# A change to a kernel

A Trainium2 kernel in Tile for eight cores. Each change is traced through the code before it is run; then its result is given, and at the end why.

## The inputs

From the reference program:

~~~python
D_MODEL = 2048
BATCH = 1
SEQ = 256
DEPTH = 2
PLE_DIM = 256
N_MIXERS = 2
RET_HEADS = 8
RET_QK_DIM = D_MODEL // RET_HEADS
RET_V_DIM = 2 * D_MODEL // RET_HEADS
RET_PROJ = 2 * RET_HEADS * RET_QK_DIM + 2 * RET_HEADS * RET_V_DIM
RET_CHUNK = 128
ROPE_BASE = 10000.0
POOL_WIDTH = 2 * D_MODEL
POOL_WINDOWS = (2, 4, 8, 16)
POOL_GROUPS = len(POOL_WINDOWS)
POOL_GROUP_DIM = POOL_WIDTH // POOL_GROUPS
N_RET_LAYERS = (DEPTH + 1) // 2
N_POOL_LAYERS = DEPTH // 2
NORM_EPS = 1e-6
GN_EPS = 1e-5
kernel_name = "retnet_pool_interleaved_hybrid"
_drawn_inputs = setup_float32
def setup_float32(seed: int = 0) -> dict:
    key = jax.random.key(0)
    ks = jax.random.split(key, 16)
    nrm = jax.random.normal
    f32 = jnp.float32
    x = nrm(ks[0], (BATCH, SEQ, D_MODEL), f32)
    p = nrm(ks[1], (DEPTH, BATCH, SEQ, PLE_DIM), f32)
    ret_norm = 1.0 + 0.02 * nrm(ks[2], (N_RET_LAYERS, D_MODEL), f32)
    ret_w_in = nrm(ks[3], (N_RET_LAYERS, D_MODEL, RET_PROJ), f32) * D_MODEL ** -0.5
    ret_w_out = nrm(ks[4], (N_RET_LAYERS, RET_HEADS * RET_V_DIM, D_MODEL), f32) * (RET_HEADS * RET_V_DIM) ** -0.5
    pool_norm = 1.0 + 0.02 * nrm(ks[5], (N_POOL_LAYERS, D_MODEL), f32)
    pool_w_in = nrm(ks[6], (N_POOL_LAYERS, D_MODEL, 2 * POOL_WIDTH), f32) * D_MODEL ** -0.5
    pool_w_group = nrm(ks[7], (N_POOL_LAYERS, POOL_GROUPS, POOL_GROUP_DIM, POOL_GROUP_DIM), f32) * POOL_GROUP_DIM ** -0.5
    pool_scale = 1.0 + 0.1 * nrm(ks[8], (N_POOL_LAYERS, POOL_WIDTH), f32)
    pool_w_out = nrm(ks[9], (N_POOL_LAYERS, POOL_WIDTH, D_MODEL), f32) * POOL_WIDTH ** -0.5
    ple_norm = 1.0 + 0.02 * nrm(ks[10], (DEPTH, D_MODEL), f32)
    ple_w_gate = nrm(ks[11], (DEPTH, D_MODEL, D_MODEL), f32) * D_MODEL ** -0.5
    ple_w_proj = nrm(ks[12], (DEPTH, PLE_DIM, D_MODEL), f32) * PLE_DIM ** -0.5
    final_norm = 1.0 + 0.02 * nrm(ks[13], (D_MODEL,), f32)
    return {"x": x, "p": p, "ret_norm": ret_norm, "ret_w_in": ret_w_in, "ret_w_out": ret_w_out,
            "pool_norm": pool_norm, "pool_w_in": pool_w_in, "pool_w_group": pool_w_group,
            "pool_scale": pool_scale, "pool_w_out": pool_w_out, "ple_norm": ple_norm,
            "ple_w_gate": ple_w_gate, "ple_w_proj": ple_w_proj, "final_norm": final_norm}
def setup_float32(seed=0):
    import zlib
    import numpy as np
    out = dict(_drawn_inputs(seed))
    spreads = {}
    factors = {'ret_norm': 2.847, 'pool_norm': 5.36, 'ple_norm': 50.847, 'final_norm': 7.686}
    for name, (base, spread) in spreads.items():
        noise = np.random.default_rng([zlib.crc32(name.encode()), seed]).standard_normal(out[name].shape)
        drawn = base * np.exp(spread * noise) if base else spread * noise
        out[name] = __import__('jax').numpy.asarray(drawn.astype(out[name].dtype))
    for name, factor in factors.items():
        out[name] = (out[name] * factor).astype(out[name].dtype)
    return out
def setup_inputs():
    return {k: jnp.asarray(v).astype(jnp.bfloat16) for k, v in setup_float32(0).items()}
~~~

## The kernel

This version passes the check below.

~~~python
import numpy as np
import ml_dtypes
import concourse.bass as bass
import concourse.tile as tile
from concourse import mybir
from concourse.libnrt import ArmIdentity
from concourse.replica_groups import get_dma_mask_from_physical
BF = mybir.dt.bfloat16
F32 = mybir.dt.float32
ALU = mybir.AluOpType
ACTF = mybir.ActivationFunctionType
P = 128
D = 2048
S = 256
DK = 256
DV = 512
HEADS = 8
NEPS = 1e-6
GEPS = 1e-5
WINDOWS = (2, 4, 8, 16)
DEPTH = 4
ALL8 = ("core_a", "core_b", "hbm")
GROUPS = [list(range(8))]
ARMS = [ArmIdentity(i, n=128) for i in range(128)]
LOG = {a.logical: i for i, a in enumerate(ARMS)}
PAS = {a.logical: a.pa for a in ARMS}
def input_shard_spec():
    return {
        "ret_w_out": (None, None, ALL8),
        "pool_norm": (None, ALL8),
        "pool_w_group": (None, ("core_a", "core_b"), None, "hbm"),
        "pool_scale": (None, ALL8),
        "pool_w_out": (None, None, ALL8),
        "ple_norm": (None, ALL8),
        "ple_w_gate": (None, None, ALL8),
        "ple_w_proj": (None, None, ALL8),
        "final_norm": (ALL8,),
    }
def _rope_tables():
    freq = 10000.0 ** (-np.linspace(0.0, 1.0, DK // 2, dtype=np.float32))
    ang = freq.astype(np.float32)[:, None] * np.arange(S, dtype=np.float32)[None, :]
    cs = np.stack([np.cos(ang.astype(np.float64)), np.sin(ang.astype(np.float64))], axis=1)
    return np.ascontiguousarray(cs.astype(ml_dtypes.bfloat16))
def _decay_tables():
    h = np.arange(HEADS, dtype=np.float64)
    lg = np.log1p(-(2.0 ** (-5.0 - h)))
    j = np.arange(P)[:, None]
    i = np.arange(P)[None, :]
    d0 = (i - j).astype(np.float64)
    diag = np.where(d0 >= 0, np.exp(np.maximum(d0, 0)[None] * lg[:, None, None]), 0.0)
    off = np.exp((d0 + P)[None] * lg[:, None, None])
    t = np.stack([diag, off], axis=2) * DK ** -0.5
    return np.ascontiguousarray(t.astype(ml_dtypes.bfloat16))
def _pool_tables():
    out = np.zeros((4, P, 3, P), np.float64)
    s = np.arange(P)[:, None]
    t = np.arange(P)[None, :]
    for g, w in enumerate(WINDOWS):
        inside = (s <= t) & (s > t - w)
        eye = np.eye(P)
        out[g, :, 0] = inside / np.minimum(t + 1, w) - eye
        out[g, :, 1] = inside / w - eye
        out[g, :, 2] = (s > t + P - w) / w
    return np.ascontiguousarray(out.astype(ml_dtypes.bfloat16))
class Stream:
    def __init__(self):
        self.now = 0.0
        self.jobs = []
        self.n = 0
    def later(self, delay, fn):
        self.n += 1
        self.jobs.append((self.now + delay, self.n, fn))
        self.jobs.sort()
    def step(self, ns):
        self.now += ns
        while self.jobs and self.jobs[0][0] <= self.now:
            self.jobs.pop(0)[2]()
    def flush(self):
        while self.jobs:
            t, _, fn = self.jobs.pop(0)
            self.now = max(self.now, t)
            fn()
def kernel(tc, ins, outs):
    nc = tc.nc
    out = outs[0]
    rope_c = nc.inline_tensor(_rope_tables(), name="rope_c")
    decay_c = nc.inline_tensor(_decay_tables(), name="decay_c")
    pool_c = nc.inline_tensor(_pool_tables(), name="pool_c")
    ET = mybir.EngineType
    with (
        tc.sbuf_pool(name="sb", bufs=1) as sb,
        tc.psum_pool(name="ps", bufs=1) as ps,
        tc.manual_schedule(engines={ET.PE, ET.SP, ET.Activation, ET.DVE, ET.Pool}),
    ):
        def T(shape, dt=BF, name=None, tag=None, bufs=1):
            return sb.tile(shape, dt, name=name, tag=tag or name, bufs=bufs)
        mmn = [0]
        def mmps(shape):
            mmn[0] += 1
            return ps.tile(shape, F32, name=f"mm{mmn[0]}", tag="mm", bufs=5)
        def tpps(shape):
            mmn[0] += 1
            return ps.tile(shape, BF, name=f"tp{mmn[0]}", tag="tp", bufs=3)
        st = Stream()
        def mm(o, l, r, start, stop):
            nc.tensor.matmul(o, l, r, start=start, stop=stop)
            st.step(r.free_size() / 1.95 if hasattr(r, "free_size") else 130)
        zr = [[T([P, 8, 256], name=f"zr{h}{e}") for e in range(2)] for h in range(2)]
        hr = [[[T([P, 8, 65], F32, name=f"hr{x}{h}{c}") for c in range(2)] for h in range(2)] for x in range(2)]
        hr += hr
        z2r = zr
        dr = [T([P, 512], name=f"dr{h}") for h in range(2)]
        shared = [t[:] for a in zr for t in a]
        shared += [t[:] for x in hr[:2] for a in x for t in a] + [t[:] for t in dr]
        flight = []
        waiting = []
        SYNC = mybir.DependencyInfo(mybir.DependencyClass.Sync, mybir.DependencyReason.DATA)
        def hold(event):
            waiting.append([event, None])
        def event(name, inst):
            for w in waiting:
                if w[0] == name:
                    tc.add_manual_dep(w[1].ins, inst.ins.name, SYNC, reason="exchange first")
        def ld(o, i, gated=True, eng=None):
            ins_ = (eng or nc.sync).dma_start(out=o, in_=i)
            if gated and len(flight) >= DEPTH:
                tc.add_manual_dep(ins_.ins, flight[-DEPTH].ins.name, SYNC, reason="queue depth")
            for w in waiting:
                if w[1] is None:
                    w[1] = ins_
            if gated is not None:
                flight.append(ins_)
        xx = T([P, 2, 4096], name="xx")
        xs = xx[:, 0, :].rearrange("p (h d) -> p h d", h=2)
        xT = xx[:, 1, :].rearrange("p (j s) -> p j s", s=S)
        xv = ins["x"][0].rearrange("(h p) d -> p h d", p=P)
        wz = T([P, 512], name="wz")
        nc.vector.memset(wz[:], 0.0)
        onesq = T([P, P], name="onesq")
        nc.vector.memset(onesq[:], 1.0)
        mhalf = T([P, 1], F32, name="mhalf")
        nc.vector.memset(mhalf[:], -0.5)
        ident = T([P, P], name="ident")
        nc.gpsimd.affine_select(out=ident[:], in_=onesq[:], pattern=[[-1, P]], compare_op=ALU.is_equal,
                                fill=0.0, base=0, channel_multiplier=1)
        def ldx(c0, c1):
            ld(xs[:, :, c0 * 128:c1 * 128], xv[:, :, c0 * 128:c1 * 128], False)
        ldx(0, 4)
        gst = T([16, P], name="gst")
        ld(gst[:], ins["ret_norm"][0].rearrange("(j p) -> j p", p=P), False)
        ldx(4, 8)
        pid = nc.sync.partition_id()
        hb = pid % 2
        grp = pid // 2
        pidp = nc.gpsimd.partition_id()
        pida = nc.scalar.partition_id()
        wq = T([P, 16, 256], name="wq")
        wk = T([P, 16, 256], name="wk")
        wv = T([P, 16, 512], name="wv")
        wg = T([P, 16, 512], name="wg")
        win = ins["ret_w_in"][0].rearrange("(j p) c -> p j c", p=P)
        def ldqk(j0, j1, eng, me, gated):
            js = slice(j0, j1)
            ld(wq[:, js, :], win[:, js, bass.ds(me * 256, 256)], gated, eng)
            ld(wk[:, js, :], win[:, js, bass.ds(me * 256 + 2048, 256)], gated, eng)
        ldqk(0, 2, nc.scalar, pida, False)
        ldqk(2, 4, nc.scalar, pida, False)
        for j0, j1 in ((4, 6), (6, 8), (8, 12), (12, 16)):
            if j0 >= 8:
                ldx(j0, j1)
            ldqk(j0, j1, nc.sync, pid, False)
        rope = T([P, 2, S], name="rope")
        ld(rope[:], rope_c[:, :, :])
        gst2 = T([10, P], name="gst2")
        fgr = T([1, 256], name="fgr")
        small = [(gst2[0:2, :], ins["pool_norm"][0].rearrange("(j p) -> j p", p=P)),
                 (gst2[2:6, :], ins["ple_norm"].rearrange("i (j p) -> (i j) p", p=P)),
                 (gst2[6:10, :], ins["pool_scale"][0].rearrange("(j p) -> j p", p=P)),
                 (fgr[:], ins["final_norm"][:].rearrange("(o c) -> o c", o=1))]
        def ld512(w, src, off, n=16):
            for q in range(n // 2):
                js = slice(q * 2, q * 2 + 2)
                ld(w[:, js, :], src[:, js, bass.ds(off, 512)])
                if q >= 2 and small:
                    ld(*small.pop(0), None)
        def ldwo(w, src, ev):
            sv = src.rearrange("(r e i p) c -> e i p r c", e=2, i=2, p=P)
            for e in range(2):
                for i in range(2):
                    for q in range(2):
                        if (e, i, q) in ev:
                            hold(ev[e, i, q])
                        ld(w[:, e, i * 8 + q * 4:i * 8 + q * 4 + 4, :], sv[e, i, :, q * 4:q * 4 + 4])
        def ldgt(w, src, k):
            sv = src.rearrange("(r k p) c -> k p r c", k=2, p=P)
            for q in range(2):
                ld(w[:, k, q * 4:q * 4 + 4, :], sv[k, :, q * 4:q * 4 + 4, :])
        ld512(wv, win, pid * 512 + 4096)
        decay = T([P, 2, P], name="decay")
        ld(decay[:], decay_c[:, :, :, :][bass.ds(pid, 1)].rearrange("o p t i -> p (o t) i"))
        ld512(wg, win, pid * 512 + 8192)
        wo = T([P, 2, 16, 256], name="wo")
        ldwo(wo, ins["ret_w_out"][0], {(1, 1, 0): "z00"})
        xo = T([P, 2, 256], name="xo")
        nc.gpsimd.tensor_copy(xo[:], xs[:, :, bass.ds(pidp * 256, 256)])
        wgt = [T([P, 2, 8, 256], name="wgt0"), None]
        pl = T([P, 2, 2, 256], name="pl")
        wpr = T([P, 2, 2, 256], name="wpr")
        def ldpl(i):
            ld(pl[:, i], ins["p"][i, 0].rearrange("(h p) c -> p h c", p=P), None)
            ld(wpr[:, i], ins["ple_w_proj"][i].rearrange("(j p) c -> p j c", p=P), None)
        hold("z01")
        ldgt(wgt[0], ins["ple_w_gate"][0], 0)
        ldpl(0)
        hold("z11")
        ldgt(wgt[0], ins["ple_w_gate"][0], 1)
        poolm = T([P, 3, P], name="poolm")
        wpu = wpg = wgr = wo2 = None
        with tc.collective(replica_groups=GROUPS, shared_outs=shared, sems=20) as cc:
            semi = [0]
            joint = {}
            def bcast(dst, src, pair=None):
                if pair in joint:
                    sem, inc0, dst0 = joint.pop(pair)
                else:
                    sem, inc0, dst0 = cc.sems[semi[0]], 0, []
                    semi[0] += 1
                inc = cc.remote_dma_broadcast_einops(dst, src, remote_sem=sem, repeat="R p f -> S p R f")
                if pair is not None and not dst0:
                    joint[pair] = (sem, inc, [dst])
                else:
                    cc.wait_inc(sem, inc0 + inc, acquire=dst0 + [dst])
            def pairx(dst, src):
                sem = cc.sems[semi[0]]
                semi[0] += 1
                for arm in tc.SwitchCoreId([mybir.EngineType.Pool], n=128):
                    to = PAS[arm.logical ^ 1]
                    mask = get_dma_mask_from_physical(LOG[arm.logical], LOG[arm.logical ^ 1])
                    cc.remote_dma(dst, src, remote_sem=sem, pid=to.pnc, routing_id=to.rid, dma_engine_mask=mask)
                cc.wait_inc(sem, bin(mask).count("1"), acquire=[dst])
            def rms(ss, name):
                r = T([P, 1], F32, name=name)
                nc.gpsimd.tensor_tensor(r[:], ss, mhalf[:], ALU.pow)
                return r
            wps = mmps([P, 512])
            for i in range(6):
                mm(wps[:], wz[:, 0:128], wz[:], True, True)
            gain = T([P, 32], F32, name="gain")
            gps = tpps([P, 16])
            nc.tensor.transpose(gps[:], gst[:], ident[0:16, 0:16])
            nc.vector.tensor_copy(gain[:, 0:16], gps[:])
            g_pool = [gain[:, 16 + c:17 + c] for c in range(2)]
            g_ple = [[gain[:, 18 + 2 * i + c:19 + 2 * i + c] for c in range(2)] for i in range(2)]
            fgn = T([P, 256], F32, name="fgn")
            def late_gains():
                gp2 = tpps([P, 10])
                nc.tensor.transpose(gp2[:], gst2[:], ident[0:10, 0:10])
                nc.vector.tensor_copy(gain[:, 16:26], gp2[:])
                fps = mmps([P, 256])
                nc.tensor.matmul(fps[:], onesq[0:1, :], fgr[:], start=True, stop=True)
                nc.scalar.copy(fgn[:], fps[:])
            def xtrans(q):
                tp = tpps([P, 2, S])
                for jj in range(2):
                    j = q * 2 + jj
                    for h in range(2):
                        nc.tensor.transpose(tp[:, jj, h * 128:(h + 1) * 128], xs[:, h, j * 128:(j + 1) * 128], ident[:])
                for jj in range(2):
                    j = q * 2 + jj
                    if q % 2 == 0:
                        nc.vector.tensor_scalar(xT[:, j, :], tp[:, jj, :], gain[:, j:j + 1], None, ALU.mult)
                    else:
                        nc.scalar.activation(xT[:, j, :], tp[:, jj, :], ACTF.Copy, scale=gain[:, j:j + 1])
            qps = mmps([P, 2, S])
            kps = mmps([P, 2, S])
            def qk(q):
                for j in range(q * 2, q * 2 + 2):
                    for w, pt in ((wq, qps), (wk, kps)):
                        wt = w[:, j, :].rearrange("p (m t) -> p t m", t=2)
                        for e in range(2):
                            nc.tensor.matmul(pt[:, e, :], wt[:, e, :], xT[:, j, :], start=(j == 0 and e == 0), stop=(j == 15 and e == 1), skip_group_check=True)
                            st.step(131)
            junk = T([P, 512], name="junk")
            ssx = [T([P, 4], F32, name=f"ssx{h}") for h in range(2)]
            def squares(q):
                for h in range(2):
                    nc.scalar.activation(junk[:], xs[:, h, q * 512:(q + 1) * 512], ACTF.Square, scale=D ** -0.5, accum_out=ssx[h][:, q:q + 1])
            xtrans(0)
            xtrans(1)
            for q in range(8):
                qk(q)
                if q < 6:
                    xtrans(q + 2)
                if q in (1, 3, 5, 7):
                    squares(q // 2)
            rot = []
            for nm, pt in (("q", qps), ("k", kps)):
                a = T([P, 2, S], F32, name="rota", tag="t2k", bufs=3)
                b = T([P, 2, S], F32, name="rotb", tag="t2k", bufs=3)
                o = T([P, 2, S], name=f"rot{nm}")
                nc.vector.tensor_tensor(a[:], pt[:], rope[:, 0:1, :].to_broadcast([P, 2, S]), ALU.mult)
                nc.vector.tensor_tensor(b[:], pt[:], rope[:, 1:2, :].to_broadcast([P, 2, S]), ALU.mult)
                nc.vector.tensor_tensor(o[:, 0, :], a[:, 0, :], b[:, 1, :], ALU.subtract)
                nc.vector.tensor_tensor(o[:, 1, :], a[:, 1, :], b[:, 0, :], ALU.add)
                rot.append(o)
            qr, kr = rot
            rx = []
            for h in range(2):
                s1 = T([P, 1], F32, name=f"s1x{h}")
                jx = T([P, 2], F32, name=f"jx{h}")
                nc.vector.scalar_tensor_tensor(jx[:], ssx[h][:, 0:2], NEPS / 2, ssx[h][:, 2:4], ALU.add, ALU.add, accum_out=s1[:])
                rx.append(rms(s1[:], f"rx{h}"))
            vt = []
            def vproj():
                pv = [mmps([P, 512]) for h in range(2)]
                for j in range(16):
                    for h in range(2):
                        mm(pv[h][:], xT[:, j, h * 128:(h + 1) * 128], wv[:, j, :], j == 0, j == 15)
                for h in range(2):
                    v = T([P, 512], name=f"v{h}")
                    nc.scalar.activation(v[:], pv[h][:], ACTF.Copy, scale=rx[h][:])
                    vt.append(v)
            sct = {}
            def scores(h):
                p = mmps([P, h + 1, P])
                for jb in range(h + 1):
                    for e in range(2):
                        mm(p[:, jb, :], kr[:, e, jb * 128:(jb + 1) * 128], qr[:, e, h * 128:(h + 1) * 128], e == 0, e == 1)
                for jb in range(h + 1):
                    t = T([P, P], name=f"sc{h}{jb}")
                    nc.vector.scalar_tensor_tensor(t[:], p[:, jb, :], rx[jb][:], decay[:, h - jb, :], ALU.mult, ALU.mult)
                    sct[h, jb] = t
            yn = {}
            norms = {}
            powers = {}
            def yproj(h):
                p = mmps([P, 512])
                for jb in range(h + 1):
                    mm(p[:], sct[h, jb][:], vt[jb][:], jb == 0, jb == h)
                stt = T([P, 6], F32, name=f"bst{h}")
                nc.vector.bn_stats(stt[:], p[:])
                mv = T([P, 2], F32, name=f"mv{h}")
                nc.vector.bn_aggr(mv[:], stt[:])
                r2 = T([P, 1], F32, name=f"r2{h}")
                nc.vector.tensor_tensor(r2[:], rx[h][:], rx[h][:], ALU.mult)
                vv = T([P, 1], F32, name=f"vv{h}")
                nc.vector.tensor_scalar(vv[:], mv[:, 1:2], r2[:], GEPS, ALU.mult, ALU.add)
                powers[h] = lambda: nc.gpsimd.tensor_tensor(vv[:], vv[:], mhalf[:], ALU.pow)
                if h == 0:
                    powers[h]()
                y = T([P, 512], name=f"yn{h}")
                yn[h] = y
                def norm(e):
                    es = slice(e * 256, e * 256 + 256)
                    if e == 0:
                        nc.vector.tensor_tensor(vv[:], vv[:], rx[h][:], ALU.mult)
                    nc.vector.tensor_scalar(y[:, es], p[:, es], mv[:, 0:1], vv[:], ALU.subtract, ALU.mult)
                norms[h] = norm
            zt = {}
            def gsilu(h, e, p, r, dst):
                es = slice(e * 256, e * 256 + 256)
                sg = T([P, 256], F32, name="sg", tag="t2k", bufs=3)
                nc.scalar.activation(sg[:], p[:], ACTF.Sigmoid, scale=r[:])
                nc.vector.scalar_tensor_tensor(dst[:, es], p[:], r[:], sg[:], ALU.mult, ALU.mult)
            def sendz(src, e, dst, nm, col=None):
                zp = T([P, 256], name=nm)
                tp = tpps([P, 256])
                for i in range(2):
                    nc.tensor.transpose(tp[:, i * 128:(i + 1) * 128], src[:, (2 * e + i) * 128:(2 * e + i + 1) * 128], ident[:])
                for i in range(2) if col is not None else range(1):
                    cs = slice(i * 128, i * 128 + 128) if col is not None else slice(0, 256)
                    sc_ = gain[:, col + 2 * e + i:col + 2 * e + i + 1] if col is not None else 1.0
                    if e == 0 and col is not None:
                        last = nc.vector.tensor_scalar(zp[:, cs], tp[:, cs], sc_, None, ALU.mult)
                    else:
                        last = nc.scalar.activation(zp[:, cs], tp[:, cs], ACTF.Copy, scale=sc_)
                event(nm.replace("zp", "z") if col is None else nm, last)
                bcast(dst[:], zp[:])
            def gproj(h):
                G = T([P, 512], name=f"Ga{h}", tag=f"G{h}")
                z = T([P, 512], name=f"z{h}")
                for e in range(2):
                    es = slice(e * 256, e * 256 + 256)
                    p = mmps([P, 256])
                    for j in range(16):
                        mm(p[:], xT[:, j, h * 128:(h + 1) * 128], wg[:, j, es], j == 0, j == 15)
                    gsilu(h, e, p, rx[h], G)
                    nc.vector.tensor_tensor(z[:, es], yn[h][:, es], G[:, es], ALU.mult)
                    st.later(2300 if h + e == 0 else 1600, lambda e=e: sendz(z, e, zr[h][e], f"zp{h}{e}"))
            def late_loads():
                nonlocal wpu, wpg, wgr, wo2
                wpu = T([P, 16, 512], name="wpu", tag="xx")
                wpg = T([P, 16, 512], name="wpg", tag="wg")
                pin = ins["pool_w_in"][0].rearrange("(r k p) c -> k p r c", k=2, p=P)
                for q in range(8):
                    ev = {0: "h001", 2: "h011", 4: "h100", 6: "h101"}.get(q)
                    if ev:
                        hold(ev)
                    k, r = q // 4, (q % 4) * 2
                    ld(wpu[:, 2 * q:2 * q + 2, :], pin[k][:, r:r + 2, bass.ds(pid * 512, 512)])
                ld(poolm[:], pool_c[:, :, :, :][bass.ds(grp, 1)].rearrange("o p t i -> p (o t) i"), None)
                wgr = T([P, 8, 512], name="wgr", tag="wk")
                wgv = ins["pool_w_group"][0, 0]
                for q in range(4):
                    off = hb * 512 + q * 256 if q < 2 else 512 - hb * 512 + (q - 2) * 256
                    ld(wgr[:, 2 * q:2 * q + 2, :], wgv[bass.ds(off, 256), :].rearrange("(j p) c -> p j c", p=P))
                for e in range(2):
                    for q in range(4):
                        k, r = q // 2, (q % 2) * 4
                        ld(wpg[:, 4 * q:4 * q + 4, e * 256:e * 256 + 256], pin[k][:, r:r + 4, bass.ds(pid * 512 + 4096 + e * 256, 256)])
                wo2 = T([P, 2, 16, 256], name="wo2", tag="wv")
                ldwo(wo2, ins["pool_w_out"][0], {(0, 1, 1): "z2p00", (1, 1, 0): "z2p01"})
                wgt[1] = T([P, 2, 8, 256], name="wgt1", tag="wq")
                ldpl(1)
                hold("z2p11")
                ldgt(wgt[1], ins["ple_w_gate"][1], 0)
                ldgt(wgt[1], ins["ple_w_gate"][1], 1)
            st.later(5500, lambda: scores(0))
            st.later(5500, lambda: scores(1))
            st.later(7000, late_gains)
            vproj()
            st.later(900, lambda: yproj(0))
            st.later(1400, lambda: norms[0](0))
            st.later(3100, lambda: norms[0](1))
            st.later(3300, lambda: yproj(1))
            st.later(5300, lambda: powers[1]())
            st.later(5900, lambda: norms[1](0))
            st.later(6000, lambda: norms[1](1))
            gproj(0)
            gproj(1)
            late_loads()
            pp = {}
            pT = {}
            def pp_t(i):
                for h in range(2):
                    tp = tpps([P, 256])
                    for c in range(2):
                        nc.tensor.transpose(tp[:, c * 128:(c + 1) * 128], pl[:, i, h, c * 128:(c + 1) * 128], ident[:])
                        st.step(66)
                    pT[i, h] = T([P, 256], name=f"pT{i}{h}")
                    nc.scalar.copy(pT[i, h][:], tp[:])
            def pp_m(i):
                for h in range(2):
                    pm = mmps([P, 256])
                    for c in range(2):
                        mm(pm[:], pT[i, h][:, c * 128:(c + 1) * 128], wpr[:, i, c, :], c == 0, c == 1)
                    t = T([P, 256], F32, name=f"pp{i}{h}")
                    nc.scalar.copy(t[:], pm[:])
                    pp[i, h] = t
            hcur = {}
            for h in range(2):
                hcur[h] = xo[:, h, :]
            def finish(x, h, c, hb_, gcol, wait):
                pay = T([P, 65], F32, name=f"pay{x}{h}{c}")
                jk = T([P, 128], name="jk", bufs=2)
                nc.scalar.activation(jk[:], hb_[:], ACTF.Square, scale=D ** -0.5, accum_out=pay[:, 64:65])
                def go():
                    tp = tpps([P, 128])
                    event(f"h{x}{h}{c}", nc.tensor.transpose(tp[:], hb_[:], ident[:]))
                    nc.vector.tensor_scalar(pay[:, 0:64].bitcast(BF), tp[:], gcol, None, ALU.mult)
                    bcast(hr[x][h][c][:], pay[:], (x, h))
                st.later(wait, go)
            def outproj(x, h, zz, w, gcols):
                hn = T([P, 256], F32, name=f"h{x}{h}")
                pc = [mmps([P, 128]) for c in range(2)]
                for e in range(2):
                    for c in range(2):
                        cs = slice(c * 128, c * 128 + 128)
                        for i in range(2):
                            for r in range(8):
                                mm(pc[c][:], zz[h][e][:, r, i * 128:(i + 1) * 128], w[:, e, i * 8 + r, cs],
                                   e == 0 and r == 0 and i == 0, e == 1 and r == 7 and i == 1)
                        if e == 1:
                            hb_ = T([P, 128], name=f"hb{x}{h}{c}")
                            nc.vector.tensor_tensor(hb_[:], pc[c][:], hcur[h][:, cs], ALU.add)
                            finish(x, h, c, hb_, gcols[c], 700)
                            nc.vector.tensor_tensor(hn[:, cs], pc[c][:], hcur[h][:, cs], ALU.add)
                hcur[h] = hn[:]
            def rstd_of(x, h):
                a = hr[x][h][0][:, :, 64:65]
                b = hr[x][h][1][:, :, 64:65]
                j8 = T([P, 8, 1], F32, name=f"j8{x}{h}")
                s1 = T([P, 1], F32, name=f"sr{x}{h}")
                nc.vector.scalar_tensor_tensor(j8[:], a, NEPS / 8, b, ALU.add, ALU.add, accum_out=s1[:])
                return rms(s1[:], f"rr{x}{h}")
            rst = {}
            last = []
            def gate(i, h, x, xn, gcols):
                hn = T([P, 256], F32, name=f"hg{x}{h}")
                old = hcur[h]
                cs = [slice(c * 128, c * 128 + 128) for c in range(2)]
                def half(c):
                    pc = mmps([P, 128])
                    for k in range(2):
                        for rr in range(8):
                            mm(pc[:], hr[x][h][k][:, rr, 0:64].bitcast(BF), wgt[i][:, k, rr, cs[c]], k == 0 and rr == 0, k == 1 and rr == 7)
                    if h == 0 and c == 0:
                        rst[x, 0] = rstd_of(x, 0)
                    sg = T([P, 128], F32, name="sgg", bufs=4)
                    hb_ = T([P, 128], name=f"hbg{x}{h}{c}") if xn is not None else None
                    res = hn[:, cs[c]] if xn is None else hb_[:]
                    pay = T([P, 65], F32, name=f"pay{'f' if xn is None else xn}{h}{c}")
                    jk = T([P, 128], name="jk", bufs=2)
                    nc.scalar.activation(sg[:], pc[:], ACTF.Sigmoid, scale=rst[x, h][:])
                    def close():
                        nc.scalar.activation(jk[:], res, ACTF.Square, scale=D ** -0.5, accum_out=pay[:, 64:65])
                        if xn is None:
                            bcast(hr[3][h][c][:], pay[:], (3, h))
                    def mul():
                        nc.vector.tensor_tensor(sg[:], sg[:], pp[i, h][:, cs[c]], ALU.mult)
                    def add():
                        nc.vector.tensor_tensor(res, sg[:], old[:, cs[c]], ALU.add)
                        if h == 0 and c == (xn is not None):
                            rst[x, 1] = rstd_of(x, 1)
                    def put():
                        nc.vector.tensor_tensor(pay[:, 0:64].bitcast(BF), res, fgn[:, cs[c]], ALU.mult)
                    def go():
                        tp = tpps([P, 128])
                        event(f"h{xn}{h}{c}", nc.tensor.transpose(tp[:], hb_[:], ident[:]))
                        nc.vector.tensor_scalar(pay[:, 0:64].bitcast(BF), tp[:], gcols[c], None, ALU.mult)
                        bcast(hr[xn][h][c][:], pay[:])
                    def keep():
                        nc.vector.tensor_tensor(hn[:, cs[c]], sg[:], old[:, cs[c]], ALU.add)
                    if xn is not None:
                        st.later(300, lambda: (mul(), add()))
                        st.later(1100, close)
                        st.later(1350, go)
                        st.later(2900, keep)
                    else:
                        while last:
                            last.pop(0)()
                        mul()
                        add()
                        put()
                        last.append(close)
                        if h == c:
                            last.pop()()
                    if xn is None and h + c == 2:
                        nc.scalar.activation(junk[:, 0:1], onesq[:, 0:1], ACTF.Sqrt)
                half(0)
                half(1)
                hcur[h] = hn[:]
            outproj(0, 0, zr, wo, g_ple[0])
            pp_t(0)
            outproj(0, 1, zr, wo, g_ple[0])
            pp_m(0)
            gate(0, 0, 0, 1, g_pool)
            gate(0, 1, 0, 1, g_pool)
            ub = {}
            G2 = {}
            rb = {}
            dT = {}
            rp = {}
            def uproj(h):
                p = mmps([P, 512])
                n = 0
                for k in range(2):
                    for r in range(8):
                        mm(p[:], hr[1][h][k][:, r, 0:64].bitcast(BF), wpu[:, 8 * k + r, :], n == 0, n == 15)
                        n += 1
                rp[h] = rstd_of(1, h)
                u = T([P, 512], name=f"u{h}", tag=f"yn{h}")
                nc.scalar.activation(u[:], p[:], ACTF.Copy, scale=rp[h][:])
                ub[h] = u
                def pool():
                    q = mmps([P, 4, P])
                    for ct in range(4):
                        cs = slice(ct * 128, ct * 128 + 128)
                        if h == 0:
                            mm(q[:, ct, :], ub[0][:, cs], poolm[:, 0, :], True, True)
                        else:
                            mm(q[:, ct, :], ub[0][:, cs], poolm[:, 2, :], True, False)
                            mm(q[:, ct, :], ub[1][:, cs], poolm[:, 1, :], False, True)
                    d = T([P, 512], name=f"dT{h}", tag=f"v{h}")
                    nc.vector.tensor_copy(d[:], q[:].rearrange("p a b -> p (a b)"))
                    dT[h] = d
                    pairx(dr[h][:], d[:])
                st.later(900, pool)
                dg = [T([P, P], name=f"dg{h}{k}") for k in range(2)]
                nc.vector.tensor_scalar(dg[0][:], ident[:], rp[h][:], None, ALU.mult)
                nc.vector.scalar_tensor_tensor(dg[1][:], ident[:], rp[h][:], dg[0][:], ALU.mult, ALU.subtract)
                def spread():
                    q = mmps([P, P])
                    for k in range(2):
                        mm(q[:], onesq[:], dg[k][:], k == 0, k == 1)
                    rb[h] = T([P, 1, P], F32, name=f"rb{h}")
                    nc.scalar.copy(rb[h][:], q[:].rearrange("p (o s) -> p o s", o=1))
                st.later(2600, spread)
            def g2proj(h, e):
                p = mmps([P, 2, P])
                for i in range(2):
                    cs = slice((2 * e + i) * 128, (2 * e + i) * 128 + 128)
                    n = 0
                    for k in range(2):
                        for r in range(8):
                            mm(p[:, i, :], wpg[:, 8 * k + r, cs], hr[1][h][k][:, r, 0:64].bitcast(BF), n == 0, n == 15)
                            n += 1
                t = T([P, 2, P], F32, name="gt", bufs=2)
                sg = T([P, 2, P], F32, name="gs", bufs=2)
                nc.vector.tensor_tensor(t[:], p[:], rb[h][:].to_broadcast([P, 2, P]), ALU.mult)
                nc.scalar.activation(sg[:], t[:], ACTF.Sigmoid)
                G2[h, e] = (t, sg)
            mixed = {}
            def mix_mm(h, e):
                pm = mmps([P, 2, P])
                for i in range(2):
                    cs = slice((2 * e + i) * 128, (2 * e + i) * 128 + 128)
                    for kt in range(8):
                        src = (dT[h] if kt < 4 else dr[h])
                        mm(pm[:, i, :], wgr[:, kt, cs], src[:, (kt % 4) * 128:(kt % 4) * 128 + 128], kt == 0, kt == 7)
                mx = T([P, 2, P], F32, name=f"mx{h}{e}")
                for i in range(2):
                    nc.scalar.activation(mx[:, i, :], pm[:, i, :], ACTF.Copy, scale=gain[:, 22 + 2 * e + i:23 + 2 * e + i])
                mixed[h, e] = mx
            def mix_out(h, e):
                t, sg = G2[h, e]
                zp = T([P, 2, P], name=f"z2p{h}{e}")
                nc.vector.tensor_tensor(t[:], t[:], sg[:], ALU.mult)
                event(f"z2p{h}{e}", nc.vector.tensor_tensor(zp[:], t[:], mixed[h, e][:], ALU.mult))
                bcast(z2r[h][e][:], zp[:].rearrange("p i s -> p (i s)"))
            uproj(0)
            uproj(1)
            mix_mm(0, 0)
            mix_mm(0, 1)
            for e in range(2):
                g2proj(0, e)
                mix_out(0, e)
            for e in range(2):
                g2proj(1, e)
                mix_mm(1, e)
                mix_out(1, e)
            outproj(2, 0, z2r, wo2, g_ple[1])
            pp_t(1)
            outproj(2, 1, z2r, wo2, g_ple[1])
            pp_m(1)
            gate(1, 0, 2, None, None)
            gate(1, 1, 2, None, None)
            st.flush()
        ofa = T([P, 2, 2048], name="ofa", tag="wgt0")
        ofs = [ofa[:, h, :].rearrange("p (r c f) -> p r c f", r=8, c=2) for h in range(2)]
        for h in range(2):
            a = hr[3][h][0][:, :, 64:65]
            b = hr[3][h][1][:, :, 64:65]
            j8 = T([P, 8, 1], F32, name=f"j8f{h}")
            s1 = T([P, 1], F32, name=f"srf{h}")
            nc.vector.scalar_tensor_tensor(j8[:], a, NEPS / 8, b, ALU.add, ALU.add, accum_out=s1[:])
            r = T([P, 1], F32, name=f"rf{h}")
            if h == 0:
                nc.gpsimd.tensor_tensor(r[:], s1[:], mhalf[:], ALU.pow)
            else:
                nc.scalar.activation(r[:], s1[:], ACTF.Sqrt)
                nc.vector.reciprocal(r[:], r[:])
            of = ofs[h]
            def sc(c, r0, r1, eng=None):
                dst, src = of[:, r0:r1, c, :], hr[3][h][c][:, r0:r1, 0:64].bitcast(BF)
                (eng or nc.vector).tensor_scalar(dst, src, r[:], None, ALU.mult)
            rows = out[0, h * 128:(h + 1) * 128, :]
            def put(r0, r1):
                nc.sync.dma_start(out=rows[:, r0 * 256:r1 * 256], in_=ofa[:, h, r0 * 256:r1 * 256])
            for r0, r1 in ((0, 2), (2, 5), (5, 8)):
                sc(0, r0, r1)
                sc(1, r0, r1, nc.gpsimd if h == 0 and r0 == 5 else None)
                put(r0, r1)
~~~

## The check

Each version is built for the chip and then run in the instruction-level simulator with its race detector on. The run must end, and the outputs must be finite and agree with the reference within bounds. A version can fail by a data race, a semaphore race, a deadlock, NaN or inf, wrong values, a read of memory that it has not written, or a refusal by the build. The simulator fills memory that was never written with NaN and refuses most reads of bytes that still belong to an earlier tile. Tile gives a tile its slot at its first write; tiles of one tag take their slots in the order in which the code first writes them, while other ready work may be reordered; a deadlock over slots is found when the kernel is built. The race detector takes semaphore waits and drains, with what follows from them, as order. Queue order serves between TensorE's matmuls and transposes, except in the row-tile case below; on another engine it does not order a compute instruction's write after an earlier compute instruction's read, whatever the distance. It also counts as data races, when nothing orders them, two engines on one PSUM bank and 32-partition quadrant, reads included; two matmuls from different row tiles of one tiling mode into one bank and quadrant; and two Pool instructions in which different Q7 cores both read or both write the same 16 partitions, the cores being counted from each operand's start partition. A wait on an engine's compute instruction covers its earlier compute instructions. Most reads of SBUF or PSUM bytes last written under another tensor's name are refused, padding included.

## Change 1, to the kernel above

~~~diff
--- before.py
+++ after.py
@@ -26,11 +26,11 @@
 PAS = {a.logical: a.pa for a in ARMS}
 def input_shard_spec():
     return {
-        "ret_w_out": (None, None, ALL8),
+        "ret_w_out": (None, "core_a", None),
         "pool_norm": (None, ALL8),
         "pool_w_group": (None, ("core_a", "core_b"), None, "hbm"),
         "pool_scale": (None, ALL8),
-        "pool_w_out": (None, None, ALL8),
+        "pool_w_out": (None, "core_a", None),
         "ple_norm": (None, ALL8),
         "ple_w_gate": (None, None, ALL8),
         "ple_w_proj": (None, None, ALL8),
@@ -105,12 +105,12 @@
         def mm(o, l, r, start, stop):
             nc.tensor.matmul(o, l, r, start=start, stop=stop)
             st.step(r.free_size() / 1.95 if hasattr(r, "free_size") else 130)
-        zr = [[T([P, 8, 256], name=f"zr{h}{e}") for e in range(2)] for h in range(2)]
+        zr = [[[T([P, 3, 256], name=f"zr{x}{h}{e}") for e in range(2)] for h in range(2)] for x in range(2)]
+        pr = [[T([P, 256], name=f"pr{x}{h}") for h in range(2)] for x in range(2)]
         hr = [[[T([P, 8, 65], F32, name=f"hr{x}{h}{c}") for c in range(2)] for h in range(2)] for x in range(2)]
         hr += hr
-        z2r = zr
         dr = [T([P, 512], name=f"dr{h}") for h in range(2)]
-        shared = [t[:] for a in zr for t in a]
+        shared = [t[:] for x in zr for a in x for t in a] + [t[:] for a in pr for t in a]
         shared += [t[:] for x in hr[:2] for a in x for t in a] + [t[:] for t in dr]
         flight = []
         waiting = []
@@ -183,14 +183,15 @@
                 ld(w[:, js, :], src[:, js, bass.ds(off, 512)])
                 if q >= 2 and small:
                     ld(*small.pop(0), None)
+        q4 = pid % 4
+        zrow = [q4 * 512, (q4 // 2 * 2 + (1 - q4 % 2)) * 512, (q4 + 2) % 4 * 512, (3 - q4) * 512]
+        zcol = [(pid + 4) % 8 * 256, pid * 256]
         def ldwo(w, src, ev):
-            sv = src.rearrange("(r e i p) c -> e i p r c", e=2, i=2, p=P)
-            for e in range(2):
-                for i in range(2):
-                    for q in range(2):
-                        if (e, i, q) in ev:
-                            hold(ev[e, i, q])
-                        ld(w[:, e, i * 8 + q * 4:i * 8 + q * 4 + 4, :], sv[e, i, :, q * 4:q * 4 + 4])
+            for c in range(2):
+                for j in range(4):
+                    if 4 * c + j in ev:
+                        hold(ev[4 * c + j])
+                    ld(w[:, c, 4 * j:4 * j + 4, :], src[bass.ds(zrow[j], 512), bass.ds(zcol[c], 256)].rearrange("(t p) c -> p t c", p=P))
         def ldgt(w, src, k):
             sv = src.rearrange("(r k p) c -> k p r c", k=2, p=P)
             for q in range(2):
@@ -200,7 +201,7 @@
         ld(decay[:], decay_c[:, :, :, :][bass.ds(pid, 1)].rearrange("o p t i -> p (o t) i"))
         ld512(wg, win, pid * 512 + 8192)
         wo = T([P, 2, 16, 256], name="wo")
-        ldwo(wo, ins["ret_w_out"][0], {(1, 1, 0): "z00"})
+        ldwo(wo, ins["ret_w_out"][0], {6: "z00"})
         xo = T([P, 2, 256], name="xo")
         nc.gpsimd.tensor_copy(xo[:], xs[:, :, bass.ds(pidp * 256, 256)])
         wgt = [T([P, 2, 8, 256], name="wgt0"), None]
@@ -216,7 +217,7 @@
         ldgt(wgt[0], ins["ple_w_gate"][0], 1)
         poolm = T([P, 3, P], name="poolm")
         wpu = wpg = wgr = wo2 = None
-        with tc.collective(replica_groups=GROUPS, shared_outs=shared, sems=20) as cc:
+        with tc.collective(replica_groups=GROUPS, shared_outs=shared, sems=24) as cc:
             semi = [0]
             joint = {}
             def bcast(dst, src, pair=None):
@@ -230,14 +231,27 @@
                     joint[pair] = (sem, inc, [dst])
                 else:
                     cc.wait_inc(sem, inc0 + inc, acquire=dst0 + [dst])
-            def pairx(dst, src):
+            def send(parts, acquire):
                 sem = cc.sems[semi[0]]
                 semi[0] += 1
                 for arm in tc.SwitchCoreId([mybir.EngineType.Pool], n=128):
-                    to = PAS[arm.logical ^ 1]
-                    mask = get_dma_mask_from_physical(LOG[arm.logical], LOG[arm.logical ^ 1])
-                    cc.remote_dma(dst, src, remote_sem=sem, pid=to.pnc, routing_id=to.rid, dma_engine_mask=mask)
-                cc.wait_inc(sem, bin(mask).count("1"), acquire=[dst])
+                    inc = 0
+                    for dst, src, bits in parts:
+                        to = PAS[arm.logical ^ bits]
+                        mask = get_dma_mask_from_physical(LOG[arm.logical], LOG[arm.logical ^ bits])
+                        cc.remote_dma(dst, src, remote_sem=sem, pid=to.pnc, routing_id=to.rid, dma_engine_mask=mask)
+                        inc += bin(mask).count("1")
+                cc.wait_inc(sem, inc, acquire=[acquire])
+            def pairx(dst, src):
+                send([(dst, src, 1)], dst)
+            zown = {}
+            def zsend(x, h, e, zp):
+                zown[x, h, e] = zp
+                d = zr[x][h][e]
+                send([(d[:, j - 1, :], zp, j) for j in (1, 2, 3)], d[:])
+            def zslot(x, h, e, j, i):
+                cs = slice(i * 128, i * 128 + 128)
+                return zown[x, h, e][:, cs] if j == 0 else zr[x][h][e][:, j - 1, cs]
             def rms(ss, name):
                 r = T([P, 1], F32, name=name)
                 nc.gpsimd.tensor_tensor(r[:], ss, mhalf[:], ALU.pow)
@@ -356,26 +370,18 @@
                         nc.vector.tensor_tensor(vv[:], vv[:], rx[h][:], ALU.mult)
                     nc.vector.tensor_scalar(y[:, es], p[:, es], mv[:, 0:1], vv[:], ALU.subtract, ALU.mult)
                 norms[h] = norm
-            zt = {}
             def gsilu(h, e, p, r, dst):
                 es = slice(e * 256, e * 256 + 256)
                 sg = T([P, 256], F32, name="sg", tag="t2k", bufs=3)
                 nc.scalar.activation(sg[:], p[:], ACTF.Sigmoid, scale=r[:])
                 nc.vector.scalar_tensor_tensor(dst[:, es], p[:], r[:], sg[:], ALU.mult, ALU.mult)
-            def sendz(src, e, dst, nm, col=None):
-                zp = T([P, 256], name=nm)
+            def sendz(src, h, e):
+                zp = T([P, 256], name=f"zp{h}{e}")
                 tp = tpps([P, 256])
                 for i in range(2):
                     nc.tensor.transpose(tp[:, i * 128:(i + 1) * 128], src[:, (2 * e + i) * 128:(2 * e + i + 1) * 128], ident[:])
-                for i in range(2) if col is not None else range(1):
-                    cs = slice(i * 128, i * 128 + 128) if col is not None else slice(0, 256)
-                    sc_ = gain[:, col + 2 * e + i:col + 2 * e + i + 1] if col is not None else 1.0
-                    if e == 0 and col is not None:
-                        last = nc.vector.tensor_scalar(zp[:, cs], tp[:, cs], sc_, None, ALU.mult)
-                    else:
-                        last = nc.scalar.activation(zp[:, cs], tp[:, cs], ACTF.Copy, scale=sc_)
-                event(nm.replace("zp", "z") if col is None else nm, last)
-                bcast(dst[:], zp[:])
+                event(f"z{h}{e}", nc.scalar.copy(zp[:], tp[:]))
+                zsend(0, h, e, zp[:])
             def gproj(h):
                 G = T([P, 512], name=f"Ga{h}", tag=f"G{h}")
                 z = T([P, 512], name=f"z{h}")
@@ -386,7 +392,7 @@
                         mm(p[:], xT[:, j, h * 128:(h + 1) * 128], wg[:, j, es], j == 0, j == 15)
                     gsilu(h, e, p, rx[h], G)
                     nc.vector.tensor_tensor(z[:, es], yn[h][:, es], G[:, es], ALU.mult)
-                    st.later(2300 if h + e == 0 else 1600, lambda e=e: sendz(z, e, zr[h][e], f"zp{h}{e}"))
+                    st.later(2300 if h + e == 0 else 1600, lambda e=e: sendz(z, h, e))
             def late_loads():
                 nonlocal wpu, wpg, wgr, wo2
                 wpu = T([P, 16, 512], name="wpu", tag="xx")
@@ -409,7 +415,7 @@
                         k, r = q // 2, (q % 2) * 4
                         ld(wpg[:, 4 * q:4 * q + 4, e * 256:e * 256 + 256], pin[k][:, r:r + 4, bass.ds(pid * 512 + 4096 + e * 256, 256)])
                 wo2 = T([P, 2, 16, 256], name="wo2", tag="wv")
-                ldwo(wo2, ins["pool_w_out"][0], {(0, 1, 1): "z2p00", (1, 1, 0): "z2p01"})
+                ldwo(wo2, ins["pool_w_out"][0], {3: "z2p00", 6: "z2p01"})
                 wgt[1] = T([P, 2, 8, 256], name="wgt1", tag="wq")
                 ldpl(1)
                 hold("z2p11")
@@ -460,21 +466,36 @@
                     nc.vector.tensor_scalar(pay[:, 0:64].bitcast(BF), tp[:], gcol, None, ALU.mult)
                     bcast(hr[x][h][c][:], pay[:], (x, h))
                 st.later(wait, go)
-            def outproj(x, h, zz, w, gcols):
+            hres = {}
+            def outproj_far(x, h, w):
+                l = x // 2
+                p = mmps([P, 256])
+                for e in range(2):
+                    for j in range(4):
+                        for i in range(2):
+                            mm(p[:], zslot(l, h, e, j, i), w[:, 0, 4 * j + 2 * e + i, :], e + j + i == 0, e + j + i == 5)
+                f = T([P, 256], name=f"far{l}{h}")
+                nc.scalar.copy(f[:], p[:])
+                send([(pr[l][h][:], f[:], 4)], pr[l][h][:])
+                hres[h] = T([P, 256], F32, name=f"hres{l}{h}")
+                def resid():
+                    nc.vector.tensor_tensor(hres[h][:], pr[l][h][:], hcur[h], ALU.add)
+                st.later(1300, resid)
+            def outproj(x, h, w, gcols):
+                l = x // 2
                 hn = T([P, 256], F32, name=f"h{x}{h}")
                 pc = [mmps([P, 128]) for c in range(2)]
                 for e in range(2):
                     for c in range(2):
                         cs = slice(c * 128, c * 128 + 128)
-                        for i in range(2):
-                            for r in range(8):
-                                mm(pc[c][:], zz[h][e][:, r, i * 128:(i + 1) * 128], w[:, e, i * 8 + r, cs],
-                                   e == 0 and r == 0 and i == 0, e == 1 and r == 7 and i == 1)
+                        for j in range(4):
+                            for i in range(2):
+                                mm(pc[c][:], zslot(l, h, e, j, i), w[:, 1, 4 * j + 2 * e + i, cs], e + j + i == 0, e + j + i == 5)
                         if e == 1:
                             hb_ = T([P, 128], name=f"hb{x}{h}{c}")
-                            nc.vector.tensor_tensor(hb_[:], pc[c][:], hcur[h][:, cs], ALU.add)
+                            nc.vector.tensor_tensor(hb_[:], pc[c][:], hres[h][:, cs], ALU.add)
                             finish(x, h, c, hb_, gcols[c], 700)
-                            nc.vector.tensor_tensor(hn[:, cs], pc[c][:], hcur[h][:, cs], ALU.add)
+                            nc.vector.tensor_tensor(hn[:, cs], pc[c][:], hres[h][:, cs], ALU.add)
                 hcur[h] = hn[:]
             def rstd_of(x, h):
                 a = hr[x][h][0][:, :, 64:65]
@@ -540,9 +561,11 @@
                 half(0)
                 half(1)
                 hcur[h] = hn[:]
-            outproj(0, 0, zr, wo, g_ple[0])
+            outproj_far(0, 0, wo)
+            outproj(0, 0, wo, g_ple[0])
+            outproj_far(0, 1, wo)
             pp_t(0)
-            outproj(0, 1, zr, wo, g_ple[0])
+            outproj(0, 1, wo, g_ple[0])
             pp_m(0)
             gate(0, 0, 0, 1, g_pool)
             gate(0, 1, 0, 1, g_pool)
@@ -617,7 +640,7 @@
                 zp = T([P, 2, P], name=f"z2p{h}{e}")
                 nc.vector.tensor_tensor(t[:], t[:], sg[:], ALU.mult)
                 event(f"z2p{h}{e}", nc.vector.tensor_tensor(zp[:], t[:], mixed[h, e][:], ALU.mult))
-                bcast(z2r[h][e][:], zp[:].rearrange("p i s -> p (i s)"))
+                zsend(1, h, e, zp[:].rearrange("p i s -> p (i s)"))
             uproj(0)
             uproj(1)
             mix_mm(0, 0)
@@ -629,9 +652,11 @@
                 g2proj(1, e)
                 mix_mm(1, e)
                 mix_out(1, e)
-            outproj(2, 0, z2r, wo2, g_ple[1])
+            outproj_far(2, 0, wo2)
+            outproj(2, 0, wo2, g_ple[1])
+            outproj_far(2, 1, wo2)
             pp_t(1)
-            outproj(2, 1, z2r, wo2, g_ple[1])
+            outproj(2, 1, wo2, g_ple[1])
             pp_m(1)
             gate(1, 0, 2, None, None)
             gate(1, 1, 2, None, None)
~~~

### Trace

1. Hunks, in the diff's order.
- Spec: `ret_w_out` and `pool_w_out` are sharded by rows over `core_a`, columns whole.
- Tiles: `zr` becomes [x][h][e] of [P,3,256], new `pr` [P,256], `z2r` goes, `shared` follows.
- `ldwo`: row and column offsets `zrow`, `zcol`; hold keys become integers.
- `sems=24`; `send`, `pairx`, `zsend`, `zslot`, `zown` are new.
- `sendz` loses its gain branch; `mix_out` calls `zsend`.
- `outproj_far` is new (one "mm" bank, tiles `far`, `hres`); `outproj` reads `hres`.

2. Which rows does a core hold? `pool_w_group` splits its groups by ("core_a","core_b") and the code takes `grp = pid // 2`, with `hbm` as `pid % 2`; ALL8 must index as pid. Together these make `core_a` equal pid//4, so the local weight is [1,2048,2048] with rows of heads 4*(pid//4) to +3. The largest slice is 1536+512=2048 rows and 1792+256=2048 columns, in bounds.

3. Does slot j meet its own rows? `zsend` sends to pid^j into slot j-1, so a core's slot j-1 comes from pid^j. For pid 5: q4=1, `zrow` = 512, (0+0)*512=0, 3*512=1536, 2*512=1024, local heads 1,0,3,2, which are 5^0, 5^1, 5^2, 5^3 modulo 4. For pid 0: 0,1,2,3; for pid 7: 3,2,1,0. Each agrees. Within a slot, block 4j+t holds rows t*128 on, and the matmul takes 4j+2e+i against z columns (2e+i)*128. The same `wo2` order matches the old "(r e i p)" layout.

4. Columns: `zcol[0]` = (pid+4)%8*256, the partner's columns; the far sum goes by `send([(pr..., f, 4)])` to pid^4. On arrival it is the other half's four heads for the receiver's columns. Near plus far is eight heads, each once. `far` is bf16, one extra rounding of a partial sum, similar to the roundings already made.

5. Accumulation flags: `e + j + i == 0` is true only at the first trip and `== 5` only at e=1,j=3,i=1. In `outproj` the two `pc` tiles are separate PSUM tiles in separate banks, so interleaving their groups clears nothing of the other; the Trainium skill's PSUM page confines the clearing to the bank and quadrants written. Operands are [128,128] against [128,256] or [128,128] in SBUF, output at most 1 KiB in a bank.

6. Semaphores: z sends 4+4, far 4, pair exchange 2, hr0 paired 2, hr1 unpaired 4, hr2 paired 2, hr3 paired 2. The sum is 24, exactly the allotment. Each semaphore is used for one exchange. Three senders share one z semaphore, but the wait asks for the full sum, so no subset can meet it.

7. Is that sum right? `inc` is reset in each arm, and after the loop it is the last arm's value. Correct if popcounts for offsets 1, 2, 3 and 4 are the same for every core. `pairx` already relied on that for offset 1. The mask function is not printed; nothing shown makes the counts differ. This stays the largest unknown, and a wrong count would show as a hang or an early read.

8. Are names set before use at emission? `zown[0,0,0]` is set by a job 2300 ns after the first half of `gproj(0)`; each half advances about 2100 ns, so it runs in the second half or just after, and `zown[0,0,1]` within `gproj(1)`. `sendz` for (1,1) is due 1600 ns after `gproj(1)`; `outproj_far(0,0)` advances 16*131=2100 ns, so it runs there, before `outproj_far(0,1)` reads it. In the pool layer `mix_out` sends at once. All are set.

9. Does `resid` precede the read of `hres[h]`? It is due 1300 ns after the far part. `outproj` steps 24 matmuls of 65.6 ns, 1575 ns, before the first `hb_`; `resid` is emitted near the 20th. For h=1 `pp_t` adds 264 ns. If the fallback of 130 ns applied, the margin grows. `hcur[h]` is still the old residual then, and in layer 1 `keep` (2900 ns) was emitted long before, at the latest during the pool projections. Closed by `st.later(1300, resid)`.

10. Did the old all-to-all z exchange order the reuse of `hr`? `hr += hr` makes hr[2] alias hr[0], hr[3] alias hr[1]. A peer's hr[2] send follows its `uproj`, which needs every core's hr[1]; a core sends its last hr[1] after its gate matmuls and statistics on hr[0]. A peer's hr[3][h] send follows `gate(1,h)`, which needs hr[2][h] from all eight; a core sends hr[2][0] only from `outproj(2,0)`, behind its `g2proj(1,1)` on TensorE, where matmuls complete in program order by the Trainium skill's TensorE page. DVE statistics of hr[1] are earlier DVE work covered by the payload's wait. The remaining broadcasts suffice. `zr` and `pr` are written once per layer buffer, so they need no such chain.

11. Deadlock: `hb_` waits for a peer's far sum, which takes as data only that peer's z inputs and weights. The wo load 6 waits for `z00`, emitted as f"z{h}{e}" and independent of wo. Keys 3 and 6 for `wo2` sit at the positions of the old (0,1,1) and (1,1,0), and `z2p00`, `z2p01` do not read `wo2`. The wpu holds `h001` and `h011` come after all wo loads on SP. Every core sends in one order.

12. PSUM slots: far holds one "mm" bank until `nc.scalar.copy`, `pc` two until DVE. With five banks, the fifth successor allocation waits for far(0,0), freed by ScalarE alone. No cycle.

13. SBUF: `zr` goes from 16384 to 12288 bytes per partition; `pr` 2048, `far` 2048, `hres` 4096 are added; growth is 4096. The listed tiles come to about 199000 bytes against about 208 KiB. It fits.

14. Operand legality: `scalar.copy` of bf16 PSUM into bf16 SBUF matches the form in `pp_t`; the DVE add has SBUF inputs from partition 0. `event` needs the copy's returned instruction; that builder is not printed. Offset arithmetic uses %, // and constant minus expression, forms like `512 - hb*512`.

15. Weighing: no index, flag, count or order was found at fault. The riskiest access is the matmul read of `zr` after `cc.wait_inc(sem, inc, acquire=[acquire])`, which closes it if the masks are uniform. The forecast is that the version passes, with a hang from unequal masks as the main alternative.

Verdict before the run: it passes the check (chance of passing: 80 in 100).

### Result

The version passed the check.

## Why change 1 passed

A near version read memory that it had not written, or went out of bounds:

~~~text
concourse.bass_interp.WorkerFailure: Worker process crashed during simulation: 1 (exit code 1), 2 (exit code 1), 3 (exit code 1), 4 (exit code 1), 5 (exit code 1), 6 (exit code 1), 7 (exit code 1), 8 (exit code 1)
Worker 1 raised RuntimeError: Attempt to read data for sbuf tensor hres00_2310 (id: 98) accessed memory that's uninitialized
(The other workers' errors are in this exception's `raised`, and on stderr.)
~~~

From that version to this one:

~~~diff
--- before.py
+++ after.py
@@ -481,5 +481,5 @@
                 def resid():
                     nc.vector.tensor_tensor(hres[h][:], pr[l][h][:], hcur[h], ALU.add)
-                st.later(1900, resid)
+                st.later(1300, resid)
             def outproj(x, h, w, gcols):
                 l = x // 2
~~~

The version could most easily have broken at the residual. `outproj` reads `hres[h]` in both adds from `pc[c]`, and the only writer is `resid`, a job that emission must reach first. `Stream.step` runs a job once emitted matmuls have advanced `now` past its due time.

Before the first `hb_`, `outproj` emits 24 matmuls: eight for each c at e=0, then eight for c=0 at e=1. Each steps 128/1.95, about 65.6 ns, so the add comes at about 1575 ns. `st.later(1300, resid)` puts the write after the 20th matmul, about 1313 ns, so the code writes `hres` before reading it and Tile can order the pair.

The near version had `st.later(1900, resid)`. There the job falls due at the 29th matmul, after the c=0 add is already emitted. That add reads a tile that nothing has written, which is the message: sbuf tensor `hres00` "accessed memory that's uninitialized". The message names the tile but not the reader; in the code only the adds in `outproj` read `hres`, and those for c=0 are emitted before the write. For h=1, `pp_t` adds 264 ns, giving 1839 ns, still short of 1900.

The deciding rule comes from the code and the message: a deferred write must be emitted before its reader. The exchange index, `zrow` and the 24 semaphores also agree on recount.

On a chip. No chip run of this version is shown, and a pass in the simulator leaves that open.

The trace in hindsight. Step 9 decided it: it set 1300 against 1575 ns and closed on the line that the near version altered. Step 1 lists `pairx` as new, but it was there before and the diff only rewrites it over `send`; this bears on nothing later. The count of 24 semaphores, the growth of 4096 bytes and the `zrow` values for pids 0, 5 and 7 recount. The pass settles, for the simulator, step 7's doubt over unequal mask counts and step 14's over the handle returned by `scalar.copy`. Step 7 rested on the mask function, which is not printed. Step 9's 130 ns fallback does not apply: at 24 × 130 = 3120 ns, the 1900 delay would have been emitted in time.

To carry over. When a change defers a tile's only write with an emission clock such as `st.later`, add up the steps emitted before the first read and check that the delay is smaller.
